# A change to a kernel

A Trainium2 kernel in raw Bass. Each change is traced through the code before it is run; then its result is given, and at the end why.

## The inputs

From the reference program:

~~~python
D_MODEL = 1024
BATCH = 1
SEQ = 256
DEPTH = 1
D_RNN = 1024
RG_BLOCKS = 4
RG_BW = D_RNN // RG_BLOCKS
CONV_W = 4
RG_C = 8.0
N_HEADS = 16
N_KV = 4
HEAD_DIM = 64
HPG = N_HEADS // N_KV
CMP_LEN = 32
CMP_STRIDE = 16
CMP_HID = 256
SEL_LEN = 64
SEL_TOPN = 16
WINDOW = 512
Q_BLK = 64
D_FF = -(-8 * D_MODEL // (3 * 256)) * 256
EPS = 1e-6
FORCE_SCORE = 1e6
Q_W = N_HEADS * HEAD_DIM
KV_W = N_KV * HEAD_DIM
IN_SPLITS = (D_RNN, D_RNN, Q_W, KV_W, KV_W, KV_W, KV_W, KV_W, KV_W, 3 * N_HEADS, 2 * D_MODEL)
D_IN = sum(IN_SPLITS)
kernel_name = "hawk_nsa_parallel_gated_hybrid"
_drawn_inputs = setup_inputs
def setup_inputs(seed: int = 0) -> dict:
    key = jax.random.key(seed)
    ks = jax.random.split(key, 32)
    f32 = jnp.float32
    L = DEPTH
    def nrm(k, shape, fan_in):
        return jax.random.normal(k, shape, f32) * (fan_in ** -0.5)
    a0 = jax.random.uniform(ks[8], (L, D_RNN), f32, 0.9, 0.999)
    return {
        "x": jax.random.normal(ks[0], (BATCH, SEQ, D_MODEL), f32),
        "norm1": 1.0 + 0.02 * jax.random.normal(ks[1], (L, D_MODEL), f32),
        "w_in": nrm(ks[2], (L, D_MODEL, D_IN), D_MODEL),
        "conv_w": nrm(ks[3], (L, CONV_W, D_RNN), CONV_W),
        "conv_b": 0.01 * jax.random.normal(ks[4], (L, D_RNN), f32),
        "rg_wa": nrm(ks[5], (L, RG_BLOCKS, RG_BW, RG_BW), RG_BW),
        "rg_ba": 0.01 * jax.random.normal(ks[6], (L, D_RNN), f32),
        "rg_wi": nrm(ks[7], (L, RG_BLOCKS, RG_BW, RG_BW), RG_BW),
        "rg_bi": 0.01 * jax.random.normal(ks[9], (L, D_RNN), f32),
        "rg_lambda": jnp.log(a0) - jnp.log1p(-a0),
        "q_norm": 1.0 + 0.02 * jax.random.normal(ks[10], (L, HEAD_DIM), f32),
        "k_norm": 1.0 + 0.02 * jax.random.normal(ks[11], (L, 3, HEAD_DIM), f32),
        "cmp_pos_k": 0.02 * jax.random.normal(ks[12], (L, CMP_LEN, HEAD_DIM), f32),
        "cmp_pos_v": 0.02 * jax.random.normal(ks[13], (L, CMP_LEN, HEAD_DIM), f32),
        "cmp_k_w1": nrm(ks[14], (L, CMP_LEN * HEAD_DIM, CMP_HID), CMP_LEN * HEAD_DIM),
        "cmp_k_w2": nrm(ks[15], (L, CMP_HID, HEAD_DIM), CMP_HID),
        "cmp_v_w1": nrm(ks[16], (L, CMP_LEN * HEAD_DIM, CMP_HID), CMP_LEN * HEAD_DIM),
        "cmp_v_w2": nrm(ks[17], (L, CMP_HID, HEAD_DIM), CMP_HID),
        "w_rg_out": nrm(ks[18], (L, D_RNN, D_MODEL), D_RNN),
        "w_nsa_out": nrm(ks[19], (L, Q_W, D_MODEL), Q_W),
        "w_o": nrm(ks[20], (L, D_MODEL, D_MODEL), D_MODEL),
        "norm2": 1.0 + 0.02 * jax.random.normal(ks[21], (L, D_MODEL), f32),
        "w_gate": nrm(ks[22], (L, D_MODEL, D_FF), D_MODEL),
        "w_up": nrm(ks[23], (L, D_MODEL, D_FF), D_MODEL),
        "w_down": nrm(ks[24], (L, D_FF, D_MODEL), D_FF),
    }
def setup_inputs(seed=0):
    import zlib
    import numpy as np
    out = dict(_drawn_inputs(seed))
    spreads = {}
    factors = {'norm1': 6.776,
     'conv_b': 7.174,
     'rg_ba': 38.505,
     'rg_bi': 34.521,
     'q_norm': 8.0,
     'k_norm': 8.0,
     'cmp_pos_k': 41.208,
     'cmp_pos_v': 64.0,
     'norm2': 13.037}
    for name, (base, spread) in spreads.items():
        noise = np.random.default_rng([zlib.crc32(name.encode()), seed]).standard_normal(out[name].shape)
        drawn = base * np.exp(spread * noise) if base else spread * noise
        out[name] = __import__('jax').numpy.asarray(drawn.astype(out[name].dtype))
    for name, factor in factors.items():
        out[name] = (out[name] * factor).astype(out[name].dtype)
    return out
~~~

## The kernel

This version passes the check below. Parts that the changes do not touch are left out, as marked.

~~~python
from contextlib import ExitStack
import numpy as np
import concourse.bass as bass
from concourse import mybir
F32 = mybir.dt.float32
F32R = mybir.dt.float32r
ALU = mybir.AluOpType
ACT = mybir.ActivationFunctionType
AX = mybir.AxisListType.X
P = 128
S = 256
D = 1024
T2 = S // P
KC = D // P
HEADS, GROUPS, DH = 16, 4, 64
DFF = 2816
FF = DFF // P
CONV = 4
EPS = 1e-6
NEG = -float(2 ** 120)
SCALE = DH ** -0.5
SLOT = 2048
ORDER = [("rx", 4), ("kk", 2), ("rg", 2), ("kc", 1), ("vc", 1), ("qa", 2), ("w1k", 2), ("qb", 2), ("w1v", 2), ("vv", 2),
         ("ry", 4), ("rgo", 4), ("mg", 8), ("nso", 4), ("wo", 4), ("gu", FF), ("dn", FF // 2)]
FIRST = {}
NSLOT = 0
for _name, _n in ORDER:
    FIRST[_name] = NSLOT
    NSLOT += _n
ACC_ORDER = [("rx", 4), ("kk", 2), ("rg", 8), ("kc", 1), ("vc", 1), ("qa", 2), ("w1k", 1), ("qb", 2), ("w1v", 1),
             ("vv", 2), ("ry", 4), ("rgo", 4), ("mg", 8), ("nso", 4), ("wo", 4), ("gu", FF), ("dn", 4)]
USE = {}
_u = 0
for _name, _n in ACC_ORDER:
    USE[_name] = _u
    _u += _n
MISC_ORDER = [("xT", 4), ("ng", 1), ("ngT", 1), ("kT", 4), ("hidk", 1), ("qTa", 2), ("kcn", 1), ("kcT", 1),
              ("qTb", 2), ("hidv", 1), ("cmps", 2), ("vrep", 1), ("pcT", 1), ("att", 4 * HEADS), ("mT", 4), ("hT2", 4)]
MISC = {}
_u = 0
for _name, _n in MISC_ORDER:
    MISC[_name] = _u
    _u += _n
RAW = 3
HL = 3
AHEAD = HL - 1
RG_A = FIRST["rg"] + 3
RG_SQ = FIRST["rg"] + 7
RG_ROOT = RG_SQ + 1
RG_SCAN = (FIRST["rg"] + 9, FIRST["rg"] + 11)
SPLIT_LAST = {15, FIRST["rg"], FIRST["rg"] + 1, FIRST["nso"] + 3, FIRST["wo"], FIRST["wo"] + 3, FIRST["wo"] + 4, FIRST["dn"]}
HEAD0 = FIRST["ry"]
G1, G2, CW, CB, BA, BI, LAM, QN, KN, PK, PV, NPRM = 0, 8, 16, 48, 56, 64, 72, 80, 81, 84, 100, 116
NG_W, W2K, W2V, NSMALL = 0, 384, 512, 640
def hybrid_layer(nc, x, stream, small_w, params, out):
    ctx = ExitStack()
    with ctx:
        def sb(name, shape, dt=F32):
            return ctx.enter_context(nc.sbuf_tensor(name, shape, dt))
        def sem(name):
            return ctx.enter_context(nc.semaphore(name))
# ... lines 62 to 65 left out
        scr = sb("scr", [P, 6144])
        h_hi = sb("h_hi", [P, KC, S], F32R)
        h_lo = sb("h_lo", [P, KC, S], F32R)
# ... lines 69 to 71 left out
        vcx = sb("vcx", [P, 2, 8, DH])
        pcT = sb("pcT", [P, 2, S])
# ... lines 74 to 78 left out
        ident = sb("ident", [P, P])
# ... lines 80 to 82 left out
        bd = sb("bd", [P, 8])
# ... lines 84 to 87 left out
        gates = sb("gates", [P, T2, 3, HEADS])
        gtmp = sb("gtmp", [48, S])
        sm = sb("sm", [P, 13, 8])
        cst = sb("cst", [P, 4, 32])
        ast = sb("ast", [P, 5, 4])
        psum = [ctx.enter_context(nc.psum_tensor(f"bank{b}", [P, 512], F32)) for b in range(8)]
# ... lines 94 to 101 left out
        hid = [v_sb[0:64, 0, 256 * j:256 * (j + 1)] for j in range(2)]
        kcn = v_sb[0:64, 1, 0:P]
        kcsq = v_sb[0:64, 1, P:P + 64]
        cexp = scr[:, 2048:2560]
        A = scr[:, 0:2048].rearrange("p (m s) -> p m s", m=KC)
        B = scr[:, 2048:4096].rearrange("p (m s) -> p m s", m=KC)
        C = scr[:, 4096:6144].rearrange("p (m s) -> p m s", m=KC)
# ... lines 109 to 134 left out
        def f(ap):
            return ap.bitcast(F32)
        def acc(u):
            return psum[u % 4]
        def misc(m):
            return psum[4 + m % 4]
        o_bank = misc(MISC["att"] + 3)[:, S:2 * S]
        def misc_count(m):
            return m + 1 if m < MISC["att"] else m + 1 - 4 * HEADS
# ... lines 144 to 147 left out
        acc_free = [sem(f"acc_free{i}") for i in range(4)]
        misc_done = sem("misc_done")
        s_done, ta_done, tb_done = sem("s_done"), sem("ta_done"), sem("tb_done")
        misc_free = [sem(f"misc_free{i}") for i in range(4)]
# ... lines 152 to 160 left out
        hid_ready, hid_hi, hid_lo = sem("hid_ready"), sem("hid_hi"), sem("hid_lo")
        c_copied = sem("c_copied")
        kcn_ready, c_shift, c_exp, c_ready = sem("kcn_ready"), sem("c_shift"), sem("c_exp"), sem("c_ready")
# ... lines 164 to 172 left out
        ya_ready, g0_tanh, m_gated, g1_ready = sem("ya_ready"), sem("g0_tanh"), sem("m_gated"), sem("g1_ready")
        merged = sem("merged")
        x1_ready, silu_ready, a_prod, a_hi_ready, a_lo_ready = sem("x1_ready"), sem("silu_ready"), sem("a_prod"), sem("a_hi_ready"), sem("a_lo_ready")
        wo_half, u_ready = sem("wo_half"), sem("u_ready")
        dn_done, res_ready, stored = sem("dn_done"), sem("res_ready"), sem("stored")
        act_chain, dve_chain, pool_chain = sem("act_chain"), sem("dve_chain"), sem("pool_chain")
        def wait_acc_free(eng, u):
            if u >= 4:
                eng.wait_ge(acc_free[u % 4], u // 4)
        def wait_misc_free(eng, m):
            if m >= 4:
                eng.wait_ge(misc_free[m % 4], m // 4)
        def wait_misc_read(eng, m):
            eng.wait_ge(misc_free[m % 4], m // 4 + 1)
        NORM_X, NORM_K, NORM_Q0, NORM_Q1, NORM_KC, NORM_X1 = range(6)
        NORM_SHAPE = [(P, 2), (P, 16), (P, 16), (P, 16), (64, 1), (P, 2)]
        RS_BEFORE = [0, 1, 3, 5, 7, 8]
        def rs_count(n, t=0):
            return RS_BEFORE[n] + t + 1
        def rs_wide(n, t, shape):
            r = rs[:, n, 8 * t:8 * t + 8]
            for _ in range(len(shape) - 2):
                r = r.unsqueeze(len(r.shape))
            return r.broadcast_to(shape)
# ... lines 197 to 200 left out
            def load(i, r):
                sp.dma_start(raw[:, r, :], stream[bass.ds(i, 1), :, :].rearrange("o p n -> (o p) n")).then_inc(landed[r], 16)
# ... lines 203 to 238 left out
            def rsqrt(n, t=0, w=None):
                p = NORM_SHAPE[n][0]
                w = w or NORM_SHAPE[n][1]
                pool.wait_ge(ms_ready, rs_count(n, t))
                c = slice(w * t, w * t + w)
                pool.tensor_tensor(rs[0:p, n, c], ms[0:p, n, c], half[0:p, 0:w], ALU.pow).then_inc(rs_ready, 1)
# ... lines 245 to 274 left out
        def _(sc):
# ... lines 276 to 278 left out
            def split_hi(i):
                if i >= NSLOT:
                    return
                sc.wait_ge(landed[i % RAW], 16 * (i // RAW + 1))
                if i >= HL:
                    sc.wait_ge(slot_done, i - HL + 1)
                sc.activation(w_hi[:, i % HL, :], raw[:, i % RAW, :], ACT.Copy).then_inc(hi_ready, 1)
            def acc_ready(slot):
                sc.wait_ge(slot_done, slot + 1)
# ... lines 288 to 293 left out
            def unit_hi(m, j, gain_col):
                sc.wait_ge(misc_done, misc_count(m))
                for e in range(2):
                    c = 2 * j + e
                    ins = sc.activation(h_hi[:, c, :], misc(m)[:, e * S:(e + 1) * S], ACT.Copy,
                                        scale=prm[:, gain_col + c:gain_col + c + 1])
                ins.then_inc(evac_hi, 1)
# ... lines 301 to 306 left out
            def squares_and_copy(name, first_slot, use, dst, n, copied):
                acc_ready(first_slot + 1)
                if n > NORM_K:
                    sc.wait_ge(sq_summed, 2 * (n - NORM_K))
                for t in range(T2):
                    sc.activation(sq[:, t, :], acc(use + t)[:, :], ACT.Square).then_inc(squares, 1)
                for t in range(T2):
                    sc.activation(dst[:, t, :], acc(use + t)[:, :], ACT.Copy).then_inc(acc_free[(use + t) % 4], 1)
            for i in range(NSLOT + 2):
# ... lines 316 to 320 left out
                if 1 <= h <= HEADS:
                    m = MISC["att"] + 4 * (h - 1)
                    sc.wait_ge(ta_done, h)
                    if h >= 2:
                        sc.wait_ge(o_done, h - 1)
                    sc.activation(pTa, misc(m + 2)[:, :], ACT.Copy).then_inc(misc_free[(m + 2) % 4], 1)
                    sc.wait_ge(tb_done, h)
                    sc.activation(pTb, misc(m + 3)[:, 0:256], ACT.Copy).then_inc(misc_free[(m + 3) % 4], 1)
                for v in range(2):
                    if i == FIRST["ry"] + 3 + 2 * v:
                        u = USE["ry"] + 2 * v + 1
                        sc.wait_ge(acc_free[u % 4], u // 4 + 1)
                        sc.activation(B[:, 4 * v:4 * v + 4, :], B[:, 4 * v:4 * v + 4, :],
                                      ACT.Gelu_apprx_tanh).then_inc(gelu_ready, 1)
                if 0 <= h < HEADS:
# ... lines 336 to 339 left out
                    for j, (a, b) in enumerate(((0, 128), (128, 256), (256, 512), (512, 768))):
# ... lines 341 to 343 left out
                                            scale=SCALE, accum_out=ast[:, 2, j:j + 1])
                        if j % 2 == 1:
                            ins.then_inc(misc_free[(m + j // 2) % 4], 1)
                for v in range(2):
                    if i == FIRST["ry"] + 3 + 2 * v:
                        for n in (2 * v, 2 * v + 1):
                            sc.wait_ge(y_ready, n + 1)
# ... lines 351 to 379 left out
                for pnl, name in enumerate(("qa", "qb")):
                    if i == FIRST[name] + 2:
                        if pnl == 0:
                            sc.wait_ge(z_lo_ready, 2)
                        squares_and_copy("q", FIRST[name], USE[name],
                                         qz[:, :, pnl * 512:(pnl + 1) * 512], NORM_Q0 + pnl, q_copied)
                    if i == FIRST[name] + 5 - pnl:
                        for v in range(2):
                            m = MISC[("qTa", "qTb")[pnl]] + v
                            sc.wait_ge(misc_done, misc_count(m))
                            pr = 4 * pnl + 2 * v
                            for e in range(2):
# ... lines 392 to 409 left out
                if i == FIRST["w1k"] + 4:
                    sc.wait_ge(misc_done, misc_count(MISC["kcn"]))
                    sc.activation(kcsq, misc(MISC["kcn"])[0:64, 0:64], ACT.Square,
                                  accum_out=ss[0:64, NORM_KC, 0:1]).then_inc(squares, 1)
                if i == FIRST["w1k"] + 6:
                    sc.wait_ge(misc_done, misc_count(MISC["kcT"]))
                    sc.activation(kc_hh, misc(MISC["kcT"])[:, 0:64], ACT.Copy, scale=prm[:, KN:KN + 1]).then_inc(evac_hi, 1)
                if i == HEAD0 - 1:
                    sc.wait_ge(c_shift, 1)
                    sc.activation(cexp, cexp, ACT.Exp, scale=SCALE).then_inc(c_exp, 1)
                r = i - FIRST["rx"] - 2
                if 0 <= r < 4:
                    sc.wait_ge(xr_ready, r + 1)
# ... lines 423 to 458 left out
                if i == RG_ROOT:
                    sc.wait_ge(asq_used, 3)
                    sc.activation(Dr[:, :, :], Dr[:, :, :], ACT.Sqrt, scale=0.25).then_inc(root_ready, 1)
                r = i - FIRST["ry"] - 1
                if 0 <= r < 4:
                    acc_ready(FIRST["ry"] + r)
                    u = USE["ry"] + r
                    sc.activation(B[:, 2 * r:2 * r + 2, :], acc(u)[:, :].rearrange("p (m s) -> p m s", m=2),
                                  ACT.Copy).then_inc(acc_free[u % 4], 1)
                for pnl in range(2):
                    if i == FIRST["rgo"] + pnl + 3:
# ... lines 470 to 517 left out
        def _(ve):
            chain = [0]
            def link(ins):
                chain[0] += 1
                ins.then_inc(dve_chain, 1)
                ve.wait_ge(dve_chain, chain[0])
            def split_lo(i):
                if i >= NSLOT:
                    return
                ve.wait_ge(hi_ready, i + 1)
                ve.tensor_tensor(w_lo[:, i % HL, :], raw[:, i % RAW, :], f(w_hi[:, i % HL, :]),
                                 ALU.subtract).then_inc(lo_ready, 1)
            def mean(n, scale):
                p, w = NORM_SHAPE[n]
                ve.tensor_scalar(ms[0:p, n, 0:w], ss[0:p, n, 0:w], scale, EPS, ALU.mult, ALU.add).then_inc(ms_ready, 1)
# ... lines 533 to 564 left out
            def unit_lo(m, j, gain_col, count):
                ve.wait_ge(evac_hi, count)
                for e in range(2):
                    c = 2 * j + e
                    ins = ve.scalar_tensor_tensor(out=h_lo[:, c, :], in0=misc(m)[:, e * S:(e + 1) * S],
                                                  scalar=prm[:, gain_col + c:gain_col + c + 1],
                                                  in1=f(h_hi[:, c, :]), op0=ALU.mult, op1=ALU.subtract)
                ins.then_inc(misc_free[m % 4], 1)
# ... lines 573 to 580 left out
            def sums(n, count):
                for t in range(T2):
                    c = slice(8 * t, 8 * t + 8)
                    ve.wait_ge(squares, count + t + 1)
                    ve.tensor_reduce(ss[:, n, c], sq[:, t, :].rearrange("p (h d) -> p h d", d=DH), AX, ALU.add).then_inc(sq_summed, 1)
                    ve.wait_ge(sq_summed, 2 * (n - NORM_K) + t + 1)
                    ve.tensor_scalar(ms[:, n, c], ss[:, n, c], 1.0 / DH, EPS, ALU.mult, ALU.add).then_inc(ms_ready, 1)
            for i in range(NSLOT + 2):
                h = i - HEAD0
                if h >= 3 and h % 2 == 1 and h <= HEADS + 1:
                    pair = (h - 3) // 2
                    ve.wait_ge(o_hi, pair + 1)
                    ve.tensor_tensor(oT[:, pair, 1, :], o_bank, f(oT[:, pair, 0, :]),
                                     ALU.subtract).then_inc(o_ready, 1)
                if 0 <= h < HEADS:
                    m = MISC["att"] + 4 * h
                    for t in range(T2):
                        ve.wait_ge(s_done, 2 * h + t + 1)
# ... lines 599 to 616 left out
                for v in range(2):
                    if i == FIRST["ry"] + 3 + 2 * v:
                        for n in (2 * v, 2 * v + 1):
                            ve.wait_ge(y_hi_ready, n + 1)
                            ve.tensor_tensor(y_lo[:, 2 * n:2 * n + 2, :], A[:, 2 * n:2 * n + 2, :], f(y_hi[:, 2 * n:2 * n + 2, :]),
                                             ALU.subtract).then_inc(y_lo_ready, 1)
                if i == HEAD0:
                    m = MISC["pcT"]
                    ve.wait_ge(misc_done, misc_count(m))
                    ve.tensor_copy(pcT[:, :, :].rearrange("p a s -> p (a s)"), misc(m)[:, :]).then_inc(misc_free[m % 4], 1)
                if i not in SPLIT_LAST:
                    split_lo(i + AHEAD)
                if i == FIRST["kk"] + 3:
                    for t in range(T2):
                        ve.wait_ge(rs_ready, rs_count(NORM_K, t))
                        u = USE["kk"] + t
                        ve.wait_ge(acc_free[u % 4], u // 4 + 1)
                        ve.tensor_tensor(kn[:, t, :].rearrange("p (c e d) -> p c e d", c=8, e=2),
                                         kz[:, t, :].rearrange("p (c d) -> p c d", c=8).unsqueeze(2).broadcast_to([P, 8, 2, DH]),
# ... lines 636 to 679 left out
                if i == FIRST["kk"] + 4:
                    for g in range(GROUPS):
                        m = MISC["kT"] + g
                        ve.wait_ge(evac_hi, 4 + g + 1)
                        for b in range(2):
                            ins = ve.scalar_tensor_tensor(out=k_ll[:, g, b * S:(b + 1) * S], in0=misc(m)[:, b * S:(b + 1) * S],
                                                          scalar=prm[:, KN + 1 + b:KN + 2 + b],
                                                          in1=f(k_hh[:, g, b * S:(b + 1) * S]), op0=ALU.mult, op1=ALU.subtract)
                        ins.then_inc(misc_free[m % 4], 1)
                for pnl, name in enumerate(("qa", "qb")):
                    if i == FIRST[name] + 2:
                        sums(NORM_Q0 + pnl, 3 + 2 * pnl)
                    if i == FIRST[name] + 5 - pnl:
                        for v in range(2):
                            m = MISC[("qTa", "qTb")[pnl]] + v
                            pr = 4 * pnl + 2 * v
# ... lines 696 to 720 left out
                if i == FIRST["w1k"] + 5:
                    ve.wait_ge(rs_ready, rs_count(NORM_KC))
                    ve.tensor_scalar(kcn.rearrange("p (e d) -> p e d", e=2),
                                     misc(MISC["kcn"])[0:64, 0:64].unsqueeze(1).broadcast_to([64, 2, DH]),
                                     rs[0:64, NORM_KC, 0:1], None, ALU.mult).then_inc(misc_free[MISC["kcn"] % 4], 1)
                if i == FIRST["w1k"] + 6:
                    m = MISC["kcT"]
                    ve.wait_ge(evac_hi, 13)
                    ve.scalar_tensor_tensor(out=kc_ll, in0=misc(m)[:, 0:64], scalar=prm[:, KN:KN + 1], in1=f(kc_hh),
                                            op0=ALU.mult, op1=ALU.subtract).then_inc(misc_free[m % 4], 1)
                if i == HEAD0 - 1:
                    ex3 = cexp.rearrange("p (c n) -> p c n", n=16)
                    for t in range(T2):
                        m = MISC["cmps"] + t
                        ve.wait_ge(misc_done, misc_count(m))
                        ve.tensor_copy(cexp[:, t * S:(t + 1) * S], misc(m)[:, 0:S]).then_inc(c_copied, 1)
                    for t in range(T2):
                        m = MISC["cmps"] + t
                        ve.wait_ge(c_copied, t + 1)
                        ct = cexp[:, t * S:(t + 1) * S]
                        ve.tensor_tensor(ct, misc(m)[:, S:2 * S], ct, ALU.add).then_inc(misc_free[m % 4], 1)
                    wait_misc_read(ve, m)
                    link(ve.tensor_reduce(cst[:, 0, :], ex3, AX, ALU.max))
                    link(ve.tensor_scalar(cst[:, 1, :], cst[:, 0, :], -1e30, None, ALU.max))
                    ve.tensor_tensor(ex3, ex3, cst[:, 1, :].unsqueeze(2).broadcast_to([P, 32, 16]), ALU.subtract).then_inc(c_shift, 1)
                    ve.wait_ge(c_exp, 1)
                    link(ve.tensor_reduce(cst[:, 0, :], ex3, AX, ALU.add))
                    link(ve.tensor_scalar(cst[:, 2, :], cst[:, 0, :], 1e-30, None, ALU.max))
                    link(ve.reciprocal(cst[:, 3, :], cst[:, 2, :]))
                    link(ve.tensor_tensor(cst[:, 2, :].rearrange("p (t h) -> p t h", t=T2),
                                          cst[:, 3, :].rearrange("p (t h) -> p t h", t=T2), gates[:, :, 0, :], ALU.mult))
                    ve.tensor_tensor(ex3, ex3, cst[:, 2, :].unsqueeze(2).broadcast_to([P, 32, 16]), ALU.mult).then_inc(c_ready, 1)
                if i == HEAD0 - 1:
                    m = MISC["vrep"]
                    ve.wait_ge(misc_done, misc_count(m))
                    for hf in range(2):
                        ins = ve.tensor_tensor(vcx[:, hf, :, :], misc(m)[:, hf * DH:(hf + 1) * DH].unsqueeze(1).broadcast_to([P, 8, DH]),
                                               bd[:, :].unsqueeze(2).broadcast_to([P, 8, DH]), ALU.mult)
                    ins.then_inc(misc_free[m % 4], 1)
                r = i - FIRST["rx"] - 2
                if 0 <= r < 4:
                    ve.wait_ge(xr_hi, r + 1)
                    ve.tensor_tensor(y_lo[:, 2 * r:2 * r + 2, :], A[:, 2 * r:2 * r + 2, :], f(y_hi[:, 2 * r:2 * r + 2, :]),
                                     ALU.subtract).then_inc(xr_lo, 1)
                r = i - FIRST["rx"] - 1
                if 0 <= r < 4:
# ... lines 767 to 849 left out
                        ve.tensor_tensor(xs[:, t, 512:1024], acc(USE["wo"] + 2 + t)[:, :], xs[:, t, 512:1024], ALU.add).then_inc(x1_ready, 1)
# ... lines 851 to 882 left out
                    ve.tensor_tensor(xv, acc(USE["dn"] + 2 * t + n)[:, :], xv, ALU.add).then_inc(res_ready, 1)
        @block.tensor
        def _(pe):
            def three(out_, l_hi, l_lo, r_hi, r_lo, start, stop):
                pe.matmul(out_, l_hi, r_hi, start=start, stop=False)
                pe.matmul(out_, l_hi, r_lo, start=False, stop=False)
                return pe.matmul(out_, l_lo, r_hi, start=False, stop=stop)
            def slot_ready(i):
                pe.wait_ge(lo_ready, i + 1)
            def direct(i, u, a_h, a_l, units=None):
                slot_ready(i)
                wait_acc_free(pe, u)
                s = i % HL
                for mt in range(2):
                    for k in range(KC):
                        if units is not None and mt == 0 and k % 2 == 0:
                            wait_misc_read(pe, units + k // 2)
                        c = k * 256 + mt * P
                        ins = three(acc(u)[:, mt * S:(mt + 1) * S], w_hi[:, s, c:c + P], w_lo[:, s, c:c + P],
                                    a_h[:, k, :], a_l[:, k, :], k == 0, k == KC - 1)
                ins.then_inc(slot_done, 1)
# ... lines 904 to 919 left out
            def h_of(t_):
                return lambda k, t: t_[:, k, t * P:(t + 1) * P]
            def o_of(e):
                return lambda k, t: oT[:, k, e, t * P:(t + 1) * P]
            def transposed_unit(m, src, j):
                wait_misc_free(pe, m)
                for e in range(2):
                    for t in range(T2):
                        c = 2 * j + e
                        ins = pe.transpose(misc(m)[:, e * S + t * P:e * S + (t + 1) * P], src[:, t, c * P:(c + 1) * P], ident[:, :])
                ins.then_inc(misc_done, 1)
            def merged_transposed(v):
                pe.wait_ge(merged, 2 * v + 2)
                for j in (2 * v, 2 * v + 1):
                    transposed_unit(MISC["mT"] + j, mrg, j)
            pe.wait_ge(consts, 4)
            def keep_busy(n):
                for _ in range(n):
                    pe.transpose(psum[3][:, 0:P], ident[:, :], ident[:, :])
# ... lines 939 to 958 left out
            def turn_a(h):
                m = MISC["att"] + 4 * h + 2
                pe.wait_ge(prob_ready, h + 1)
                wait_misc_free(pe, m)
                for b, t, src in ((0, 0, 0), (0, 1, 256), (1, 0, 128), (1, 1, 512)):
                    ins = pe.transpose(misc(m)[:, b * S + t * P:b * S + (t + 1) * P], prob[:, src:src + P], ident[:, :])
                ins.then_inc(ta_done, 1)
            def turn_b(h):
                m = MISC["att"] + 4 * h + 3
                wait_misc_free(pe, m)
                if h >= 2 and h % 2 == 0:
                    pe.wait_ge(o_ready, h // 2)
                for b, src in ((0, 384), (1, 640)):
                    ins = pe.transpose(misc(m)[:, b * P:(b + 1) * P], prob[:, src:src + P], ident[:, :])
                ins.then_inc(tb_done, 1)
            def values(h):
                g = h // (HEADS // GROUPS)
                m = MISC["att"] + 4 * h + 2
                o = o_bank[64 * (h % 2):64 * (h % 2) + 64, :]
                wait_misc_read(pe, m)
                wait_misc_read(pe, m + 1)
                for b in range(2):
                    pe.matmul(o, v_sb[:, 0, b * S + g * DH:b * S + (g + 1) * DH], pTa[:, b * S:(b + 1) * S],
                              start=b == 0, stop=False)
                pe.matmul(o, vcx[:, h // 8, h % 8, :], pcT[:, h // 8, :], start=False, stop=True)
# ... lines 984 to 986 left out
                ins.then_inc(o_done, 1)
            for i in range(NSLOT):
                h = i - HEAD0
                if h == 0:
                    m = MISC["pcT"]
                    pe.wait_ge(c_ready, 1)
                    wait_misc_free(pe, m)
                    for hf in range(2):
                        for t in range(T2):
                            ins = pe.transpose(misc(m)[:, hf * S + t * P:hf * S + (t + 1) * P],
                                               cexp[:, t * S + hf * P:t * S + (hf + 1) * P], ident[:, :])
                    ins.then_inc(misc_done, 1)
                if 1 <= h <= HEADS:
                    turn_a(h - 1)
                if 0 <= h < HEADS:
# ... lines 1002 to 1004 left out
                for name in ("kc", "vc", "rx", "ry", "gu"):
                    r = i - FIRST[name]
                    if 0 <= r < dict(ORDER)[name]:
                        units = {FIRST["rx"]: MISC["xT"], FIRST["gu"]: MISC["hT2"]}.get(i)
                        direct(i, USE[name] + r, h_hi, h_lo, units)
                for name in ("kk", "vv", "qa", "qb", "mg"):
                    r = i - FIRST[name]
                    if 0 <= r < dict(ORDER)[name]:
# ... lines 1013 to 1090 left out
                if i == FIRST["kk"] + 3:
                    pe.wait_ge(kn_ready, 2)
                    for g in range(GROUPS):
                        m = MISC["kT"] + g
                        wait_misc_free(pe, m)
                        for b in range(2):
                            for t in range(T2):
                                c = (4 * b + g) * P
                                ins = pe.transpose(misc(m)[:, b * S + t * P:b * S + (t + 1) * P], kn[:, t, c:c + P], ident[:, :])
                        ins.then_inc(misc_done, 1)
                if i == FIRST["w1k"] + 2 or i == FIRST["w1v"] + 2:
                    j = 0 if i == FIRST["w1k"] + 2 else 1
                    m = MISC["hidk"] if j == 0 else MISC["hidv"]
                    pe.wait_ge(hid_ready, j + 1)
                    wait_misc_free(pe, m)
                    for c in range(2):
                        ins = pe.transpose(misc(m)[:, 64 * c:64 * c + 64], hid[j][:, c * P:(c + 1) * P], ident[0:64, 0:64])
                    ins.then_inc(misc_done, 1)
                if i == FIRST["w1k"] + 3:
# ... lines 1110 to 1112 left out
                    for c in range(2):
                        w = slice(W2K + 64 * c, W2K + 64 * c + 64)
                        l = slice(64 * c, 64 * c + 64)
                        ins = three(misc(m)[0:64, 0:64], hidk_hi[:, l], hidk_lo[:, l], sw_hi[:, w], sw_lo[:, w], c == 0, c == 1)
                    ins.then_inc(misc_done, 1)
                if i == FIRST["w1k"] + 5:
                    m = MISC["kcT"]
                    wait_misc_read(pe, MISC["kcn"])
                    wait_misc_free(pe, m)
                    pe.transpose(misc(m)[:, 0:64], kcn, ident[0:64, 0:64]).then_inc(misc_done, 1)
                for pnl, name in enumerate(("qa", "qb")):
                    if i == FIRST[name] + 4 - pnl:
                        pe.wait_ge(qn_ready, 2 * pnl + 2)
                        for v in range(2):
                            m = MISC[("qTa", "qTb")[pnl]] + v
                            wait_misc_free(pe, m)
                            for jj in range(2):
                                for t in range(T2):
                                    c = (4 * pnl + 2 * v + jj) * P
                                    ins = pe.transpose(misc(m)[:, jj * S + t * P:jj * S + (t + 1) * P], qz[:, t, c:c + P], ident[:, :])
                            ins.then_inc(misc_done, 1)
                if i == HEAD0 - 2:
                    m = MISC["cmps"]
                    wait_misc_read(pe, MISC["kcT"])
                    wait_misc_read(pe, MISC["qTb"] + 1)
                    pe.wait_ge(masks_r, 1)
                    for t in range(T2):
# ... lines 1140 to 1179 left out
def _chunks(w, n):
    return w.reshape(-1, 128, n).transpose(1, 0, 2)
def _direct(w):
    c = _chunks(w, w.shape[1])
    return [c[:, :, 256 * j:256 * (j + 1)].reshape(128, SLOT) for j in range(w.shape[1] // 256)]
def _panels(w, halves_first=False):
    c = _chunks(w, w.shape[1])
    n = w.shape[1] // 512
    order = [(j, e) for e in range(2) for j in range(n)] if halves_first else [(j, e) for j in range(n) for e in range(2)]
    return [c[:, 4 * e:4 * e + 4, 512 * j:512 * (j + 1)].reshape(128, SLOT) for j, e in order]
# ... lines 1190 to 1193 left out
    rx, ry, q, kc, vc, ks, vs, kw, vw, ng, mg = [w_in[:, at[i]:at[i + 1]] for i in range(11)]
    def pairs(w):
        return w.reshape(1024, 2, 2, 64).transpose(0, 2, 1, 3).reshape(1024, 256)
# ... lines 1197 to 1204 left out
    gu = np.concatenate([a["w_gate"][0].reshape(1024, FF, 1, 128), a["w_up"][0].reshape(1024, FF, 1, 128)], 2)
    slots += _direct(gu.reshape(1024, 2 * DFF))
    dn = _chunks(a["w_down"][0], 1024)
    slots += [dn[:, 2 * r:2 * r + 2].reshape(128, SLOT) for r in range(FF // 2)]
    stream = np.ascontiguousarray(np.stack(slots, 0))
    def cols(v):
        return v.reshape(-1, 128).T
    small = np.concatenate([_chunks(ng, 48).reshape(128, 384), _chunks(a["cmp_k_w2"][0], 64).reshape(128, 128),
                            _chunks(a["cmp_v_w2"][0], 64).reshape(128, 128)], 1)
    def both(v):
        return np.concatenate([v, v]).reshape(128, 1)
# ... lines 1216 to 1222 left out
def kernel(**inputs):
    import concourse.bacc as _bacc
    from concourse.bass_utils import run_bass_kernel_spmd as _run
    nc = _bacc.Bacc("TRN2", target_bir_lowering=False, num_devices=1)
    arrays = lay_out(inputs)
    args = [nc.dram_tensor(n, a.shape, mybir.dt.from_np(a.dtype), kind="ExternalInput").ap() for n, a in arrays.items()]
    res = nc.dram_tensor("out_dram", (S, D), F32, kind="ExternalOutput").ap()
    hybrid_layer(nc, *args, res)
    r = _run(nc, [arrays], core_ids=[0])
    return r.results[0]["out_dram"].reshape(1, S, D)
~~~

## The check

Each version is built for the chip and then run in the instruction-level simulator with its race detector on. The run must end, and the outputs must be finite and agree with the reference within bounds. A version can fail by a data race, a semaphore race, a deadlock, NaN or inf, wrong values, a read of memory that it has not written, or a refusal by the build. The simulator fills memory that was never written with NaN and refuses most reads of bytes that still belong to an earlier tile.

## Change 1, to the kernel above

~~~diff
--- before.py
+++ after.py
@@ -28,14 +28,15 @@
     FIRST[_name] = NSLOT
     NSLOT += _n
 ACC_ORDER = [("rx", 4), ("kk", 2), ("rg", 8), ("kc", 1), ("vc", 1), ("qa", 2), ("w1k", 1), ("qb", 2), ("w1v", 1),
-             ("vv", 2), ("ry", 4), ("rgo", 4), ("mg", 8), ("nso", 4), ("wo", 4), ("gu", FF), ("dn", 4)]
+             ("vv", 2), ("ry0", 1), ("pcT", 1), ("ry1", 3), ("rgo", 4), ("mg", 8), ("nso", 4), ("wo", 4), ("gu", FF), ("dn", 4)]
 USE = {}
 _u = 0
 for _name, _n in ACC_ORDER:
     USE[_name] = _u
     _u += _n
+USE_RY = [USE["ry0"]] + [USE["ry1"] + _n for _n in range(3)]
 MISC_ORDER = [("xT", 4), ("ng", 1), ("ngT", 1), ("kT", 4), ("hidk", 1), ("qTa", 2), ("kcn", 1), ("kcT", 1),
-              ("qTb", 2), ("hidv", 1), ("cmps", 2), ("vrep", 1), ("pcT", 1), ("att", 4 * HEADS), ("mT", 4), ("hT2", 4)]
+              ("qTb", 2), ("hidv", 1), ("cmps", 2), ("vrep", 1), ("att", 4 * HEADS), ("mT", 4), ("hT2", 4)]
 MISC = {}
 _u = 0
 for _name, _n in MISC_ORDER:
@@ -102,7 +103,7 @@
         hid = [v_sb[0:64, 0, 256 * j:256 * (j + 1)] for j in range(2)]
         kcn = v_sb[0:64, 1, 0:P]
         kcsq = v_sb[0:64, 1, P:P + 64]
-        cexp = scr[:, 2048:2560]
+        cexp = scr[:, 4096:4608]
         A = scr[:, 0:2048].rearrange("p (m s) -> p m s", m=KC)
         B = scr[:, 2048:4096].rearrange("p (m s) -> p m s", m=KC)
         C = scr[:, 4096:6144].rearrange("p (m s) -> p m s", m=KC)
@@ -173,7 +174,7 @@
         ya_ready, g0_tanh, m_gated, g1_ready = sem("ya_ready"), sem("g0_tanh"), sem("m_gated"), sem("g1_ready")
         merged = sem("merged")
         x1_ready, silu_ready, a_prod, a_hi_ready, a_lo_ready = sem("x1_ready"), sem("silu_ready"), sem("a_prod"), sem("a_hi_ready"), sem("a_lo_ready")
-        wo_half, u_ready = sem("wo_half"), sem("u_ready")
+        wo_half, u_ready, pcT_done = sem("wo_half"), sem("u_ready"), sem("pcT_done")
         dn_done, res_ready, stored = sem("dn_done"), sem("res_ready"), sem("stored")
         act_chain, dve_chain, pool_chain = sem("act_chain"), sem("dve_chain"), sem("pool_chain")
         def wait_acc_free(eng, u):
@@ -328,7 +329,7 @@
                     sc.activation(pTb, misc(m + 3)[:, 0:256], ACT.Copy).then_inc(misc_free[(m + 3) % 4], 1)
                 for v in range(2):
                     if i == FIRST["ry"] + 3 + 2 * v:
-                        u = USE["ry"] + 2 * v + 1
+                        u = USE_RY[2 * v + 1]
                         sc.wait_ge(acc_free[u % 4], u // 4 + 1)
                         sc.activation(B[:, 4 * v:4 * v + 4, :], B[:, 4 * v:4 * v + 4, :],
                                       ACT.Gelu_apprx_tanh).then_inc(gelu_ready, 1)
@@ -344,6 +345,9 @@
                                             scale=SCALE, accum_out=ast[:, 2, j:j + 1])
                         if j % 2 == 1:
                             ins.then_inc(misc_free[(m + j // 2) % 4], 1)
+                if i == HEAD0:
+                    sc.wait_ge(c_shift, 1)
+                    sc.activation(cexp, cexp, ACT.Exp, scale=SCALE).then_inc(c_exp, 1)
                 for v in range(2):
                     if i == FIRST["ry"] + 3 + 2 * v:
                         for n in (2 * v, 2 * v + 1):
@@ -383,7 +387,7 @@
                             sc.wait_ge(z_lo_ready, 2)
                         squares_and_copy("q", FIRST[name], USE[name],
                                          qz[:, :, pnl * 512:(pnl + 1) * 512], NORM_Q0 + pnl, q_copied)
-                    if i == FIRST[name] + 5 - pnl:
+                    if i == FIRST[name] + 5:
                         for v in range(2):
                             m = MISC[("qTa", "qTb")[pnl]] + v
                             sc.wait_ge(misc_done, misc_count(m))
@@ -411,12 +415,9 @@
                     sc.wait_ge(misc_done, misc_count(MISC["kcn"]))
                     sc.activation(kcsq, misc(MISC["kcn"])[0:64, 0:64], ACT.Square,
                                   accum_out=ss[0:64, NORM_KC, 0:1]).then_inc(squares, 1)
-                if i == FIRST["w1k"] + 6:
+                if i == FIRST["w1k"] + 7:
                     sc.wait_ge(misc_done, misc_count(MISC["kcT"]))
                     sc.activation(kc_hh, misc(MISC["kcT"])[:, 0:64], ACT.Copy, scale=prm[:, KN:KN + 1]).then_inc(evac_hi, 1)
-                if i == HEAD0 - 1:
-                    sc.wait_ge(c_shift, 1)
-                    sc.activation(cexp, cexp, ACT.Exp, scale=SCALE).then_inc(c_exp, 1)
                 r = i - FIRST["rx"] - 2
                 if 0 <= r < 4:
                     sc.wait_ge(xr_ready, r + 1)
@@ -462,7 +463,7 @@
                 r = i - FIRST["ry"] - 1
                 if 0 <= r < 4:
                     acc_ready(FIRST["ry"] + r)
-                    u = USE["ry"] + r
+                    u = USE_RY[r]
                     sc.activation(B[:, 2 * r:2 * r + 2, :], acc(u)[:, :].rearrange("p (m s) -> p m s", m=2),
                                   ACT.Copy).then_inc(acc_free[u % 4], 1)
                 for pnl in range(2):
@@ -592,6 +593,21 @@
                     ve.wait_ge(o_hi, pair + 1)
                     ve.tensor_tensor(oT[:, pair, 1, :], o_bank, f(oT[:, pair, 0, :]),
                                      ALU.subtract).then_inc(o_ready, 1)
+                if i == HEAD0:
+                    ex3 = cexp.rearrange("p (c n) -> p c n", n=16)
+                    for t in range(T2):
+                        m = MISC["cmps"] + t
+                        ve.wait_ge(misc_done, misc_count(m))
+                        ve.tensor_copy(cexp[:, t * S:(t + 1) * S], misc(m)[:, 0:S]).then_inc(c_copied, 1)
+                    for t in range(T2):
+                        m = MISC["cmps"] + t
+                        ve.wait_ge(c_copied, t + 1)
+                        ct = cexp[:, t * S:(t + 1) * S]
+                        ve.tensor_tensor(ct, misc(m)[:, S:2 * S], ct, ALU.add).then_inc(misc_free[m % 4], 1)
+                    wait_misc_read(ve, m)
+                    link(ve.tensor_reduce(cst[:, 0, :], ex3, AX, ALU.max))
+                    link(ve.tensor_scalar(cst[:, 1, :], cst[:, 0, :], -1e30, None, ALU.max))
+                    ve.tensor_tensor(ex3, ex3, cst[:, 1, :].unsqueeze(2).broadcast_to([P, 32, 16]), ALU.subtract).then_inc(c_shift, 1)
                 if 0 <= h < HEADS:
                     m = MISC["att"] + 4 * h
                     for t in range(T2):
@@ -621,11 +637,27 @@
                             ve.tensor_tensor(y_lo[:, 2 * n:2 * n + 2, :], A[:, 2 * n:2 * n + 2, :], f(y_hi[:, 2 * n:2 * n + 2, :]),
                                              ALU.subtract).then_inc(y_lo_ready, 1)
                 if i == HEAD0:
-                    m = MISC["pcT"]
-                    ve.wait_ge(misc_done, misc_count(m))
-                    ve.tensor_copy(pcT[:, :, :].rearrange("p a s -> p (a s)"), misc(m)[:, :]).then_inc(misc_free[m % 4], 1)
+                    ex3 = cexp.rearrange("p (c n) -> p c n", n=16)
+                    ve.wait_ge(c_exp, 1)
+                    link(ve.tensor_reduce(cst[:, 0, :], ex3, AX, ALU.add))
+                    link(ve.tensor_scalar(cst[:, 2, :], cst[:, 0, :], 1e-30, None, ALU.max))
+                    link(ve.reciprocal(cst[:, 3, :], cst[:, 2, :]))
+                    link(ve.tensor_tensor(cst[:, 2, :].rearrange("p (t h) -> p t h", t=T2),
+                                          cst[:, 3, :].rearrange("p (t h) -> p t h", t=T2), gates[:, :, 0, :], ALU.mult))
+                    ve.tensor_tensor(ex3, ex3, cst[:, 2, :].unsqueeze(2).broadcast_to([P, 32, 16]), ALU.mult).then_inc(c_ready, 1)
                 if i not in SPLIT_LAST:
                     split_lo(i + AHEAD)
+                if i == HEAD0:
+                    m = MISC["vrep"]
+                    ve.wait_ge(misc_done, misc_count(m))
+                    for hf in range(2):
+                        ins = ve.tensor_tensor(vcx[:, hf, :, :], misc(m)[:, hf * DH:(hf + 1) * DH].unsqueeze(1).broadcast_to([P, 8, DH]),
+                                               bd[:, :].unsqueeze(2).broadcast_to([P, 8, DH]), ALU.mult)
+                    ins.then_inc(misc_free[m % 4], 1)
+                if i == HEAD0 + 1:
+                    u = USE["pcT"]
+                    ve.wait_ge(pcT_done, 1)
+                    ve.tensor_copy(pcT[:, :, :].rearrange("p a s -> p (a s)"), acc(u)[:, :]).then_inc(acc_free[u % 4], 1)
                 if i == FIRST["kk"] + 3:
                     for t in range(T2):
                         ve.wait_ge(rs_ready, rs_count(NORM_K, t))
@@ -689,7 +721,7 @@
                 for pnl, name in enumerate(("qa", "qb")):
                     if i == FIRST[name] + 2:
                         sums(NORM_Q0 + pnl, 3 + 2 * pnl)
-                    if i == FIRST[name] + 5 - pnl:
+                    if i == FIRST[name] + 5:
                         for v in range(2):
                             m = MISC[("qTa", "qTb")[pnl]] + v
                             pr = 4 * pnl + 2 * v
@@ -723,40 +755,11 @@
                     ve.tensor_scalar(kcn.rearrange("p (e d) -> p e d", e=2),
                                      misc(MISC["kcn"])[0:64, 0:64].unsqueeze(1).broadcast_to([64, 2, DH]),
                                      rs[0:64, NORM_KC, 0:1], None, ALU.mult).then_inc(misc_free[MISC["kcn"] % 4], 1)
-                if i == FIRST["w1k"] + 6:
+                if i == FIRST["w1k"] + 7:
                     m = MISC["kcT"]
                     ve.wait_ge(evac_hi, 13)
                     ve.scalar_tensor_tensor(out=kc_ll, in0=misc(m)[:, 0:64], scalar=prm[:, KN:KN + 1], in1=f(kc_hh),
                                             op0=ALU.mult, op1=ALU.subtract).then_inc(misc_free[m % 4], 1)
-                if i == HEAD0 - 1:
-                    ex3 = cexp.rearrange("p (c n) -> p c n", n=16)
-                    for t in range(T2):
-                        m = MISC["cmps"] + t
-                        ve.wait_ge(misc_done, misc_count(m))
-                        ve.tensor_copy(cexp[:, t * S:(t + 1) * S], misc(m)[:, 0:S]).then_inc(c_copied, 1)
-                    for t in range(T2):
-                        m = MISC["cmps"] + t
-                        ve.wait_ge(c_copied, t + 1)
-                        ct = cexp[:, t * S:(t + 1) * S]
-                        ve.tensor_tensor(ct, misc(m)[:, S:2 * S], ct, ALU.add).then_inc(misc_free[m % 4], 1)
-                    wait_misc_read(ve, m)
-                    link(ve.tensor_reduce(cst[:, 0, :], ex3, AX, ALU.max))
-                    link(ve.tensor_scalar(cst[:, 1, :], cst[:, 0, :], -1e30, None, ALU.max))
-                    ve.tensor_tensor(ex3, ex3, cst[:, 1, :].unsqueeze(2).broadcast_to([P, 32, 16]), ALU.subtract).then_inc(c_shift, 1)
-                    ve.wait_ge(c_exp, 1)
-                    link(ve.tensor_reduce(cst[:, 0, :], ex3, AX, ALU.add))
-                    link(ve.tensor_scalar(cst[:, 2, :], cst[:, 0, :], 1e-30, None, ALU.max))
-                    link(ve.reciprocal(cst[:, 3, :], cst[:, 2, :]))
-                    link(ve.tensor_tensor(cst[:, 2, :].rearrange("p (t h) -> p t h", t=T2),
-                                          cst[:, 3, :].rearrange("p (t h) -> p t h", t=T2), gates[:, :, 0, :], ALU.mult))
-                    ve.tensor_tensor(ex3, ex3, cst[:, 2, :].unsqueeze(2).broadcast_to([P, 32, 16]), ALU.mult).then_inc(c_ready, 1)
-                if i == HEAD0 - 1:
-                    m = MISC["vrep"]
-                    ve.wait_ge(misc_done, misc_count(m))
-                    for hf in range(2):
-                        ins = ve.tensor_tensor(vcx[:, hf, :, :], misc(m)[:, hf * DH:(hf + 1) * DH].unsqueeze(1).broadcast_to([P, 8, DH]),
-                                               bd[:, :].unsqueeze(2).broadcast_to([P, 8, DH]), ALU.mult)
-                    ins.then_inc(misc_free[m % 4], 1)
                 r = i - FIRST["rx"] - 2
                 if 0 <= r < 4:
                     ve.wait_ge(xr_hi, r + 1)
@@ -889,11 +892,13 @@
                 return pe.matmul(out_, l_lo, r_hi, start=False, stop=stop)
             def slot_ready(i):
                 pe.wait_ge(lo_ready, i + 1)
-            def direct(i, u, a_h, a_l, units=None):
+            def direct(i, u, a_h, a_l, units=None, between=None):
                 slot_ready(i)
                 wait_acc_free(pe, u)
                 s = i % HL
                 for mt in range(2):
+                    if mt == 1 and between is not None:
+                        between()
                     for k in range(KC):
                         if units is not None and mt == 0 and k % 2 == 0:
                             wait_misc_read(pe, units + k // 2)
@@ -932,6 +937,15 @@
                 pe.wait_ge(merged, 2 * v + 2)
                 for j in (2 * v, 2 * v + 1):
                     transposed_unit(MISC["mT"] + j, mrg, j)
+            def compressed_transposed():
+                u = USE["pcT"]
+                pe.wait_ge(c_ready, 1)
+                wait_acc_free(pe, u)
+                for hf in range(2):
+                    for t in range(T2):
+                        ins = pe.transpose(acc(u)[:, hf * S + t * P:hf * S + (t + 1) * P],
+                                           cexp[:, t * S + hf * P:t * S + (hf + 1) * P], ident[:, :])
+                ins.then_inc(pcT_done, 1)
             pe.wait_ge(consts, 4)
             def keep_busy(n):
                 for _ in range(n):
@@ -987,15 +1001,6 @@
                 ins.then_inc(o_done, 1)
             for i in range(NSLOT):
                 h = i - HEAD0
-                if h == 0:
-                    m = MISC["pcT"]
-                    pe.wait_ge(c_ready, 1)
-                    wait_misc_free(pe, m)
-                    for hf in range(2):
-                        for t in range(T2):
-                            ins = pe.transpose(misc(m)[:, hf * S + t * P:hf * S + (t + 1) * P],
-                                               cexp[:, t * S + hf * P:t * S + (hf + 1) * P], ident[:, :])
-                    ins.then_inc(misc_done, 1)
                 if 1 <= h <= HEADS:
                     turn_a(h - 1)
                 if 0 <= h < HEADS:
@@ -1006,7 +1011,8 @@
                     r = i - FIRST[name]
                     if 0 <= r < dict(ORDER)[name]:
                         units = {FIRST["rx"]: MISC["xT"], FIRST["gu"]: MISC["hT2"]}.get(i)
-                        direct(i, USE[name] + r, h_hi, h_lo, units)
+                        direct(i, USE_RY[r] if name == "ry" else USE[name] + r, h_hi, h_lo, units,
+                               compressed_transposed if i == HEAD0 + 1 else None)
                 for name in ("kk", "vv", "qa", "qb", "mg"):
                     r = i - FIRST[name]
                     if 0 <= r < dict(ORDER)[name]:
@@ -1098,9 +1104,8 @@
                                 c = (4 * b + g) * P
                                 ins = pe.transpose(misc(m)[:, b * S + t * P:b * S + (t + 1) * P], kn[:, t, c:c + P], ident[:, :])
                         ins.then_inc(misc_done, 1)
-                if i == FIRST["w1k"] + 2 or i == FIRST["w1v"] + 2:
-                    j = 0 if i == FIRST["w1k"] + 2 else 1
-                    m = MISC["hidk"] if j == 0 else MISC["hidv"]
+                if i == FIRST["w1k"] + 2:
+                    j, m = 0, MISC["hidk"]
                     pe.wait_ge(hid_ready, j + 1)
                     wait_misc_free(pe, m)
                     for c in range(2):
@@ -1115,13 +1120,13 @@
                         l = slice(64 * c, 64 * c + 64)
                         ins = three(misc(m)[0:64, 0:64], hidk_hi[:, l], hidk_lo[:, l], sw_hi[:, w], sw_lo[:, w], c == 0, c == 1)
                     ins.then_inc(misc_done, 1)
-                if i == FIRST["w1k"] + 5:
+                if i == FIRST["w1k"] + 6:
                     m = MISC["kcT"]
                     wait_misc_read(pe, MISC["kcn"])
                     wait_misc_free(pe, m)
                     pe.transpose(misc(m)[:, 0:64], kcn, ident[0:64, 0:64]).then_inc(misc_done, 1)
                 for pnl, name in enumerate(("qa", "qb")):
-                    if i == FIRST[name] + 4 - pnl:
+                    if i == FIRST[name] + 4:
                         pe.wait_ge(qn_ready, 2 * pnl + 2)
                         for v in range(2):
                             m = MISC[("qTa", "qTb")[pnl]] + v
@@ -1131,7 +1136,14 @@
                                     c = (4 * pnl + 2 * v + jj) * P
                                     ins = pe.transpose(misc(m)[:, jj * S + t * P:jj * S + (t + 1) * P], qz[:, t, c:c + P], ident[:, :])
                             ins.then_inc(misc_done, 1)
-                if i == HEAD0 - 2:
+                if i == FIRST["w1v"] + 2:
+                    j, m = 1, MISC["hidv"]
+                    pe.wait_ge(hid_ready, j + 1)
+                    wait_misc_free(pe, m)
+                    for c in range(2):
+                        ins = pe.transpose(misc(m)[:, 64 * c:64 * c + 64], hid[j][:, c * P:(c + 1) * P], ident[0:64, 0:64])
+                    ins.then_inc(misc_done, 1)
+                if i == HEAD0 - 1:
                     m = MISC["cmps"]
                     wait_misc_read(pe, MISC["kcT"])
                     wait_misc_read(pe, MISC["qTb"] + 1)
~~~

### Trace

1. The hunks in order.
   - `ACC_ORDER` splits "ry" into ry0, pcT and ry1. "pcT" leaves `MISC_ORDER`.
   - `cexp` moves from scr 2048:2560 to 4096:4608.
   - `pcT_done` is added. Two ACT uses of `USE["ry"]` become `USE_RY`.
   - ACT's compressed Exp moves from i = HEAD0-1 to HEAD0. The qTb evacuation moves one iteration later, as does kcT's.
   - DVE's compressed softmax and `vcx` move to HEAD0. The `pcT` copy moves to HEAD0+1 and reads an acc bank. The qTb and kcT evacuations move one later.
   - PE: `direct` gains `between`. `compressed_transposed` is added and the old h == 0 block is removed. kcT and qTb go one later, hidv comes after qTb, and cmps moves from HEAD0-2 to HEAD0-1.

2. Numbering. FIRST: rx 0, kk 4, rg 6, kc 8, vc 9, qa 10, w1k 12, qb 14, w1v 16, vv 18, ry 20, rgo 24, so HEAD0 = 20. MISC: hidk 10, qTa 11-12, kcn 13, kcT 14, qTb 15-16, hidv 17, cmps 18-19, vrep 20; att starts at 21, where it was 22. USE: w1v 21, vv 22-23, ry0 24, pcT 25, ry1 26-28, rgo 29.

3. Does the PE issue misc units in numeric order, as `misc_count` needs? qTa comes at i = 14 and kcn at 15. At i = 18 the text order is kcT, qTb, hidv. cmps comes at 19. That is 11, 12, 13, 14, 15, 16, 17, 18, 19. The vrep producer is in lines left out. With the pcT unit and its `misc_done` increment both gone, mT0 = 85 gives count 22, which follows vrep's 21. Consistent.

4. Does the later kcT break the `evac_hi` count of 13? xT and kT give 8, and the four q units bring it to 12. ACT at i = 19 runs the qb block before the `w1k + 7` block, so kcT is the 13th. DVE's `wait_ge(evac_hi, 13)` still matches.

5. Can the cmps waits at PE i = 19 hang? They need kcT free (misc_free[2] >= 4) and unit 16 free (misc_free[0] >= 5). DVE does both at i = 19, from PE work of i = 18. Slot 19 needs `lo_ready` 20, given by DVE at i = 17. No cycle.

6. Is kcn, in `v_sb[0:64, 1, 0:P]`, overwritten before its later transpose? The transpose is now at the end of PE i = 18. The vv writer of `v_sb` is left out, but vv results are complete only after slot 19, whose matmuls follow the transpose on PE. The Trainium skill's TensorE page says matmuls complete in program order, so a writer gated on slot 19 is ordered behind it.

7. Does the HEAD0 softmax deadlock? DVE i = 20 first waits for `misc_done` 19 and 20 from PE i = 19, then frees misc banks 2 and 3. Head 0's scores need units 21 and 22: bank 1 after hidv, bank 2 after cmps0. Both come. ACT does head 0's exponentials, then waits `c_shift` 1, which DVE issued before its head work. DVE then waits `c_exp` 1, makes `c_ready`, and does `split_lo(22)`. PE slot 21 waits `c_ready` only after its mt = 0 half. This closes on the printed lines.

8. Does the cexp move collide with C? The readers and writers of C and the aliases in lines 109 to 134 are left out, so this stays undecided. The B overlap with ry0's copy at ACT i = 21 is gone.

9. Acc banks. At PE i = 21, `direct` uses u = 26, bank 2, waiting acc_free[2] >= 6 (vv's use 22). `between` uses u = 25, bank 1, waiting acc_free[1] >= 6 (w1v's use 21). The transposes write a different bank from the running matmuls, and the mt = 0 group has already finished, so no accumulation bits are disturbed. DVE's copy raises acc_free[1] to 7, which rgo's u = 29 needs (29 // 4 = 7). Counts agree.

10. Who orders the DVE write of `pcT` before its reader? The reader is in `values`: `pe.matmul(o, vcx[:, h // 8, h % 8, :], pcT[:, h // 8, :], ...)`. Its waits are `wait_misc_read(pe, m)` and `wait_misc_read(pe, m + 1)`.
    - Before the change, head 0 had m = 24 and m + 1 = 25. Unit 25 is misc bank 1 and needs misc_free[1] >= 7. Units 1, 5, 9, 13, 17, 21 and 25 fill that count, and unit 21 was pcT, incremented by the DVE copy. The wait covered the copy.
    - After it, m = 23 (bank 3, count 6) and m + 1 = 24 (bank 0, count 7). Bank 0's units are 0, 4, 8, 12, 16, 20, 24. Unit 20 is vrep, so `vcx` is covered. The pcT copy now increments only acc_free[1], and neither wait looks at it.

11. Could another wait cover it before head 0's `values`? The DVE copy sits at i = 21 after head 1's work and after `split_lo(23)`.
    - PE slot 22 needs `lo_ready` 23, from DVE i = 20. Slot 23 needs `lo_ready` 24, from `split_lo(23)`, still before the copy in DVE's stream.
    - `prob_ready` 2 belongs to head 1, whose DVE part is before the copy.
    - acc waits: slot 22 uses u = 27, bank 3; slot 23 uses u = 28, bank 0. The first PE wait for acc_free[1] >= 7 is slot 24's.
    - `turn_b` waits `o_ready` only from h = 2, and the first `o_ready` is at DVE i = 23.
    - ACT's `pTa` and `pTb` copies for head 0 come at the start of ACT i = 21, waiting `ta_done` and `tb_done`, with no link to the copy.

12. Could `values(0)` run late enough? ACT at i = 22 waits `o_done` 1 before copying head 1's `pTa`. PE's `turn_a(2)` at i = 23 needs that bank freed. So `values(0)` must issue before PE i = 23, before slot 24's wait. The call site and lines 984 to 986 are left out, but those lines follow the read. A wait on acc_free[1] or a second use of `pcT_done` would be new, since acc use 25 was formerly another tile's, and the diff adds none.

13. The same test for the overwriting side: `cexp` is read by PE before `pcT_done`, and DVE waits `pcT_done` 1 before reading bank 1. The transposes themselves are guarded; only the SBUF result is not.

14. Weighing. Schedule and counts hold elsewhere. The DVE write of `pcT` and PE's read of it in `values(0)` have no semaphore between them, whatever the timing. The mt = 1 half of slot 21 probably gives the copy time to land, which would keep values right but not order the accesses; a late copy would instead give wrong values. The race detector should report the unordered pair first. The forecast is a data race on `pcT`.

Verdict before the run: it fails with a data race (chance of passing: 6 in 100).

### Result

The version failed with a data race.

~~~text
RaceCondition: Single-core race (core 0)
WRITE(pcT) without proper synchronization with prior op READ(pcT) which is PE instruction #976, but this WRITE is only synchronized with PE instructions through #949.
Prior Instruction I-2932 :  PE Matmult out=[dt.float32@bank4_set+256:[[512, 64], [1, 256]]] in=[dt.float32@pcT_set:[[512, 128], [1, 256]], dt.float32@vcx_set:[[1024, 128], [1, 64]]] start_tensor_calc=False stop_tensor_calc=True tile_size=(128, 64) tile_position=(0, 0) 
Current Instruction I-1355 : DVE TensorCopy wait:S[pcT_done]>=1 out=[dt.float32@pcT_set:[[512, 128], [1, 512]]] in=[dt.float32@bank1_set:[[512, 128], [1, 512]]]  update:S[acc_free1]++1
~~~

## Trying a fix

Step 10 found this pair: READ is `values(0)`'s `pcT` matmul, PE #976; WRITE is DVE's copy from bank1. PE #949 is likely the last transpose before `pcT_done`, 24 matmuls and two value matmuls earlier. The read must wait for acc_free[1] >= 7.

~~~diff
--- before.py
+++ after.py
@@ -995,4 +995,6 @@
                     pe.matmul(o, v_sb[:, 0, b * S + g * DH:b * S + (g + 1) * DH], pTa[:, b * S:(b + 1) * S],
                               start=b == 0, stop=False)
+                if h == 0:
+                    pe.wait_ge(acc_free[USE["pcT"] % 4], USE["pcT"] // 4 + 1)
                 pe.matmul(o, vcx[:, h // 8, h % 8, :], pcT[:, h // 8, :], start=False, stop=True)
                 for b in range(2):
~~~

Use 25 gives acc_free[1] >= 7, reached only by the DVE copy, so head 0's read follows it and later heads follow in PE order. The copy needs head 1's scores and `split_lo(23)`, whose printed waits ask nothing of `values(0)`; slot 21 is issued before it. A cycle could hide only in left-out lines. The larger risk is a second race behind this one, likely over `cexp` in C's columns or the moved evacuations. Chance of passing: 76 in 100.

The patched version passed the check.

The run confirms that waiting for `acc_free[1]` >= 7 satisfies the check and does not hang; the patched version was not run on a chip. It cures the fault: head 0's `pcT` matmul, and all PE work behind it, now wait for the DVE copy, which gives up their overlap with head 1's DVE work and `split_lo(23)`. That the left-out lines close no cycle was presumed in the forecast; the simulator found none.

## Why change 1 failed

The deciding rule comes from the Trainium skill's architecture overview: engines run in parallel and synchronize only through semaphores. A consumer on PE therefore needs a wait that can pass only after the DVE write has completed, through that write's own increment or through one ordered after it.

Before the change, the count demanded for `misc(m + 1)` included the release given by the `pcT` copy, so a wait meant for `pTb` also protected `pcT`. Moving that release to `acc_free` removed the cover. On a chip the read could take stale or partly written `pcT`, so the harm is real.

The trace in hindsight. Step 10 decided it, and step 11 ruled out the other waits. Step 14's "probably gives the copy time to land" was a guess. The message lists the READ as the prior operation, which speaks against it. Steps 3, 6, 8 and 12 rested partly on left-out lines: vrep's producer, the writer of `v_sb`, the aliases of C, and the call site of `values`. The patched version keeps the moved `cexp`, the new misc order and the new acc uses. Its pass therefore settles the questions of steps 3, 5, 6, 7 and 8 for the simulator, and nothing for the chip.

To carry over. When the increment that follows a write moves to another semaphore, list the consumers whose waits covered that write only through the old count. Then recompute those counts, and give each consumer left uncovered a wait that is ordered after the write.
